# A change to a kernel

A Trainium2 kernel in Tile. Each change is traced through the code before it is run; then its result is given, and at the end why.

## The inputs

From the reference program:

~~~python
D_MODEL = 1024
BATCH = 1
SEQ = 1024
DEPTH = 1
MEM_LEN = 256
ROPE_THETA = 10000.0
EPS = 1e-6
Q_BLOCK = 128
DSA_HEADS = 8
DSA_HEAD_DIM = 64
IDX_HEADS = 8
IDX_DIM = 64
TOPK_MAX = 256
MLA_HEADS = 8
MLA_NOPE = 64
MLA_ROPE = 32
MLA_QK = MLA_NOPE + MLA_ROPE
MLA_V = 64
MLA_Q_RANK = 256
MLA_KV_RANK = 128
MEM_HEADS = 4
MEM_HEAD_DIM = 64
N_GROUPS = 4
EXPERTS_PER_GROUP = 4
N_EXPERTS = N_GROUPS * EXPERTS_PER_GROUP
TOPK_IN_GROUP = 2
D_EXPERT = 256
DSA_WIDTH = DSA_HEADS * DSA_HEAD_DIM
MLA_WIDTH = MLA_HEADS * MLA_V
IN_SIZES = (DSA_WIDTH, DSA_HEAD_DIM, DSA_HEAD_DIM, IDX_HEADS * IDX_DIM, IDX_DIM, IDX_HEADS,
            MLA_Q_RANK, MLA_KV_RANK, MLA_ROPE, D_MODEL, D_MODEL)
IN_OFFSETS = tuple(int(v) for v in np.cumsum(IN_SIZES)[:-1])
N_IN = int(sum(IN_SIZES))
kernel_name = 'hybrid_dsa_mla_hmoe_block'
~~~

The reference program's inputs, by name, type and shape:

~~~text
x: float32 [1, 1024, 1024]
mem: float32 [1, 256, 1024]
positions: int32 [1, 1024]
attn_norm_g: float32 [1, 1024]
w_in: float32 [1, 1024, 3688]
dsa_q_norm_g: float32 [1, 64]
dsa_k_norm_g: float32 [1, 64]
mla_cq_norm_g: float32 [1, 256]
mla_ckv_norm_g: float32 [1, 128]
mla_w_uq: float32 [1, 256, 768]
mla_w_ukv: float32 [1, 128, 1024]
mla_q_norm_g: float32 [1, 96]
mla_k_norm_g: float32 [1, 96]
w_branch_dsa: float32 [1, 512, 1024]
w_branch_mla: float32 [1, 512, 1024]
w_out: float32 [1, 1024, 1024]
mem_x_norm_g: float32 [1, 1024]
mem_norm_g: float32 [1, 1024]
mem_w_q: float32 [1, 1024, 256]
mem_w_kv: float32 [1, 1024, 512]
mem_q_norm_g: float32 [1, 64]
mem_k_norm_g: float32 [1, 64]
mem_w_o: float32 [1, 256, 1024]
moe_norm_g: float32 [1, 1024]
moe_w_group: float32 [1, 1024, 4]
moe_w_expert: float32 [1, 1024, 16]
moe_expert_bias: float32 [1, 16]
moe_w_gate: float32 [1, 16, 1024, 256]
moe_w_up: float32 [1, 16, 1024, 256]
moe_w_down: float32 [1, 16, 256, 1024]
~~~

## The kernel

This version passes the check below. Parts that the changes do not touch are left out, as marked.

~~~python
import math
from contextlib import ExitStack, nullcontext
from itertools import islice
import concourse.bass as bass
import concourse.tile as tile
from concourse import mybir
from concourse.bass import ds
F32 = mybir.dt.float32
F32R = mybir.dt.float32r
BF16 = mybir.dt.bfloat16
I32 = mybir.dt.int32
AF = mybir.ActivationFunctionType
OP = mybir.AluOpType
AX = mybir.AxisListType
PSUM = bass.MemoryType.PSUM
DRAM = bass.MemoryType.DRAM
S, D, T, KD = 1024, 1024, 8, 8
EPS = 1e-6
NEG = -float(2.0 ** 100)
NE = 16
EXP = 1280
ORDER_ = (0, 1, 15, 2, 8, 3, 9, 4, 10, 5, 11, 6, 12, 7, 13, 14)
LEAD_AT = 4
EARLY = 4
# ... lines 25 to 31 stand in the diff
        V, G = nc.vector, nc.gpsimd
        til = lambda sh, nm, dt=F32: rt.tile(sh, dt, name=nm)
        self.til = til
        self.lg = til([128, T, 20], "lg")
        self.bias = K.row('moe_expert_bias', 0, 16, "e_bias", rt)
        self.iot = til([128, 16], "iot_f")
        ioti = til([128, 16], "iot_i", I32)
        G.iota(ioti, pattern=[[1, 16]], base=0, channel_multiplier=0)
# ... lines 40 to 42 left out
        G.iota(toki, pattern=[[128, T]], base=-S, channel_multiplier=1)
        G.tensor_copy(rows[:, :, D + 3], toki)
        G.memset(rows[:, :, D + 4:ROW], 0.0)
# ... lines 46 to 49 left out
        self.U = til([128, 128], "U", BF16)
        G.tensor_scalar(self.U, K.tri, 0.0, None, op0=OP.is_lt)
        self.onesb = til([128, 128], "onesb", BF16)
        G.memset(self.onesb, 1.0)
        self.base = til([128, T + 1, 16], "base")
        G.tensor_scalar(self.base[:, 0], self.iot, float(EXP), None, op0=OP.mult)
        self.lift = til([128, 16], "lift")
        G.tensor_copy(self.lift, self.base[:, 0])
# ... lines 58 to 60 left out
    def step(self, t):
        for a, b in self.GROUPS:
# ... lines 63 to 67 left out
    def pump(self, n):
        while self.todo and n and not self.hold:
            n -= 1
            r = next(self.todo[0], 1)
            if r == 1:
                self.todo.pop(0)
            self.hold = r == 2 and n < 10 ** 5
    def group(self, t0, t1):
        K, til0 = self.K, self.til
        nc = K.nc
# ... lines 78 to 86 stand in the diff
        mx, m2 = til([128, n], "mx"), til([128, n], "m2")
        eq = til([128, n, 4], "eq")
        def first_max(src, o):
            V.tensor_reduce(mx, src, AX.X, OP.max)
            yield
            V.tensor_tensor(eq, src, bc(mx), op=OP.is_equal)
            yield
            V.tensor_mul(eq, eq, w4)
            yield
            V.tensor_reduce(m2, eq, AX.X, OP.max)
            yield
            V.tensor_tensor(o, eq, bc(m2), op=OP.is_equal)
            yield
        both = til([128, n, 2, 16], "both")
        A.activation(both[:, :, 0, :], l16, AF.Exp, scale=-1.0)
        og = til([128, n, 4], "og")
        yield from first_max(l4, og)
# ... lines 104 to 107 left out
        yield
        V.reciprocal(both[:, :, 0, :], both[:, :, 0, :])
        yield
        V.tensor_add(both[:, :, 1, :], both[:, :, 0, :], self.bias[:, None, :].to_broadcast([128, n, 16]))
        yield
        pr = til([128, n, 2, 4, 4], "pr")
        ab = til([128, n, 2, 4], "ab")
        for z in (1, 0):
            V.tensor_mul(pr[:, :, z], both[:, :, z].rearrange("p t (g j) -> p t g j", g=4), og[:, :, :, None].to_broadcast([128, n, 4, 4]))
            yield
        for z in (1, 0):
            V.tensor_reduce(ab[:, :, z], pr[:, :, z].rearrange("p t g j -> p t j g"), AX.X, OP.add)
            yield
# ... lines 121 to 123 left out
        for z in range(2):
            yield from first_max(bg, o[:, :, z])
            if z == 0:
                V.scalar_tensor_tensor(bg, o[:, :, 0], -3.0e38, bg, op0=OP.mult, op1=OP.add)
            V.tensor_mul(oc[:, :, z].rearrange("p t (g j) -> p t g j", g=4), og[:, :, :, None].to_broadcast([128, n, 4, 4]), o[:, :, z][:, :, None, :].to_broadcast([128, n, 4, 4]))
            yield
        sel = til([128, n, 16], "sel", BF16)
        V.tensor_add(sel, oc[:, :, 0], oc[:, :, 1])
        selr = sel.rearrange("p t e -> p (t e)")
        yield 2
        w = n * 16
        pre = K.tp()
        nc.tensor.matmul(pre[:, 128:128 + w], self.onesb, selr, start=True, stop=True)
        nc.tensor.matmul(pre[:, 0:w], self.U, selr, start=True, stop=True)
        yield
        tmp4, tmp1 = til([128, n, 2, 4], "tmp4"), til([128, n, 16], "tmp1")
        V.tensor_mul(tmp4, o, ag[:, :, None, :].to_broadcast([128, n, 2, 4]))
        yield
        V.tensor_reduce(a_, tmp4, AX.X, OP.add)
        yield
        pg, den = til([128, n], "pg"), til([128, n], "den")
        V.tensor_reduce(pg, dg, AX.X, OP.add)
        yield
        V.tensor_reduce(den, a_, AX.X, OP.add)
        yield
        V.tensor_mul(den, den, pg)
        V.tensor_mul(tmp1, oc[:, :, 0], self.iot[:, None, :].to_broadcast([128, n, 16]))
        yield
        V.reciprocal(den, den)
        V.tensor_reduce(self.rows[:, t0:t1, D + 2], tmp1, AX.X, OP.add)
        yield
        V.tensor_mul(self.rows[:, t0:t1, D:D + 2], a_, bc(den, 2))
        yield
        pos, tmp, pc, ix = til([128, n, 16], "pos"), til([128, n, 2, 16], "tmp16"), til([128, n, 2], "pc"), til([128, n, 2], "ix", I32)
        V.tensor_add(self.base[:, t0 + 1], self.base[:, t0], pre[:, 128:144])
        yield
        V.tensor_add(pos, pre[:, 0:w].rearrange("p (t e) -> p t e", e=16), self.base[:, t0:t1])
        yield
        V.tensor_mul(tmp, oc, pos[:, :, None, :].to_broadcast([128, n, 2, 16]))
        yield
        V.tensor_reduce(pc, tmp, AX.X, OP.add)
        yield
        self.last_ix = V.tensor_copy(ix, pc)
        yield
        for t in range(n):
            for z in range(2):
                q = nc.gpsimd.indirect_dma_start(out=K.d_xs[:], out_offset=bass.IndirectOffsetOnAxis(ap=ix[:, t, z:z + 1], axis=0), in_=self.rows[:, t0 + t], in_offset=None)
                for p in self.puts:
                    K.tc.declare_no_dep(q.ins, p.ins, reason="other rows of the table")
                self.puts.append(q)
                if t0 >= EARLY:
                    self.late.append(q)
        for t in range(1, n):
            V.tensor_add(self.base[:, t0 + t + 1], self.base[:, t0 + t], pre[:, 128 + 16 * t:144 + 16 * t])
        if t1 == LEAD_AT:
            self.lead()
        if t1 == EARLY:
            V.tensor_tensor(self.base[:, t1], self.base[:, t1], self.lift, op=OP.max)
    def lead(self):
        V, til = self.K.nc.vector, self.til
        key, m, num = til([128, 16], "lkey"), til([128, 1], "lmx"), til([128, 16], "lnum")
        own, e = til([128, 2, 16], "lown"), til([128, 2], "le")
        V.tensor_sub(key, self.base[:, LEAD_AT], self.base[:, 0])
        V.scalar_tensor_tensor(key, key, 16.0, self.w16, op0=OP.mult, op1=OP.add)
# ... lines 188 to 198 left out
    def places(self, lp):
        nc = self.K.nc
        V, G = nc.vector, nc.gpsimd
        til = lambda sh, nm, dt=F32: lp.tile(sh, dt, name=nm)
        key, cnt = til([128, 16], "key"), self.til([128, 16], "cnt")
        V.tensor_sub(cnt, self.base[:, T], self.base[:, 0])
        V.scalar_tensor_tensor(key, cnt, 16.0, self.w16, op0=OP.mult, op1=OP.add)
        V.tensor_scalar(key[:, 0:1], key[:, 0:1], 131072.0, None, op0=OP.add)
        V.scalar_tensor_tensor(key, self.shift, 65536.0, key, op0=OP.mult, op1=OP.add)
        gt, oh, ex = (til([128, 16, 16], nm) for nm in ("gt", "oh", "ex"))
        rank, v, nb = til([128, 16], "rank"), til([1, 2, 16], "ex_s"), self.nb
        V.tensor_tensor(gt, key[:, None, :].to_broadcast([128, 16, 16]), key[:, :, None].to_broadcast([128, 16, 16]), op=OP.is_gt)
        V.tensor_reduce(rank, gt, AX.X, OP.add)
        V.tensor_tensor(oh, rank[:, None, :].to_broadcast([128, 16, 16]), self.iot[:, :, None].to_broadcast([128, 16, 16]), op=OP.is_equal)
        V.tensor_mul(ex, oh, self.iot[:, None, :].to_broadcast([128, 16, 16]))
# ... lines 214 to 216 left out
        V.tensor_mul(ex[0:1], oh[0:1], cnt[0:1, None, :].to_broadcast([1, 16, 16]))
# ... lines 218 to 224 left out
        V.tensor_scalar(cbi, cbi, 7, None, op0=OP.logical_shift_right)
        V.tensor_copy(cb, cbi)
        V.tensor_sub(cb, cb, room[:, 1])
        V.tensor_tensor(v[:, 1], v[:, 1], room[:, 0], op=OP.is_gt)
        V.tensor_mul(cb, cb, v[:, 1])
        V.tensor_copy(nb[:, 32:48], cb)
        V.tensor_reduce(cb[:, 0:1], cb, AX.X, OP.add)
# ... lines 232 to 238 stand in the diff
        V, A, G = nc.vector, nc.scalar, nc.gpsimd
        g = mc.tile([128, 2, KD], F32, name="g_cols")
        for i, nm in enumerate(('mem_x_norm_g', 'moe_norm_g')):
            nc.sync.dma_start(g[:, i], I[nm][0].rearrange("(k p) -> p k", p=128))
        u.wq = []
        for k0 in range(0, KD, 2):
            raw = K.wraw.tile([128, 512], F32, name="wr")
            hi, lo = wq.tile([128, 512], F32R, name="mwh", bufs=4), wq.tile([128, 512], F32R, name="mwl", bufs=4)
            for i in range(2):
                h, k = slice(i * 256, i * 256 + 256), k0 + i
                nc.sync.dma_start(raw[:, h], I['mem_w_q'][0, k * 128:(k + 1) * 128, :])
                K.split_g(hi[:, h], lo[:, h], raw[:, h], g[:, 0, k:k + 1])
                u.wq.append((hi[:, h], lo[:, h]))
        raw = K.wraw.tile([128, 512], F32, name="wr")
        wr = raw[:, 0:160].rearrange("p (k n) -> p k n", k=KD)
        nc.sync.dma_start(wr[:, :, 0:4], I['moe_w_group'][0].rearrange("(k p) n -> p k n", p=128))
        nc.sync.dma_start(wr[:, :, 4:20], I['moe_w_expert'][0].rearrange("(k p) n -> p k n", p=128))
        V.tensor_mul(wr, wr, g[:, 1, :, None].to_broadcast([128, KD, 20]))
        u.wr = mc.tile([128, KD, 40], F32R, name="w_router")
        K.split(u.wr[:, :, 0:20], u.wr[:, :, 20:40], wr)
        u.two = mc.tile([40, 20], F32, name="two")
# ... lines 260 to 266 stand in the diff
        u.kst = mc.tile([128, 2, 2, 256], F32R, name="mkst2")
        nc.sync.dma_start(u.kst.bitcast(F32), K.d_memk.bitcast(F32))
        u.half = mc.tile([128, 2], F32, name="half1")
        G.memset(u.half, 0.0)
        for e in range(2):
            G.memset(u.half[64 * e:64 * e + 64, e:e + 1], 1.0)
        u.ap = cl.enter_context(K.tc.tile_pool(name="ma", bufs=2))
        u.junk = lambda: u.ap.tile([128, 2, 256], F32, name="mq_sq", bufs=1)
# ... lines 275 to 283 stand in the diff
        if i % 2 == 1 and 0 <= i - 1 < T:
            u.A((i - 1) // 2)
        if i in (3, 4):
            u.om_router(i % 2)
        u.route.pump(3)
    def om_router(u, j):
        K, nc = u.K, u.K.nc
        ps = K.acc()[:, 0:20]
        for h in range(2):
            q = K.tp()
            raw = K.wraw.tile([128, 512], F32, name="wr")
            nc.sync.dma_start(raw, K.I['mem_w_o'][0, j * 128:j * 128 + 128, h * 512:h * 512 + 512])
            for i in range(4):
                nc.tensor.transpose(q[:, i * 128:i * 128 + 128], raw[:, i * 128:i * 128 + 128], K.ident)
            t = u.junk().rearrange("p a b -> p (a b)")
            nc.scalar.activation(t, q, AF.Copy)
# ... lines 300 to 302 left out
    def A(u, p):
        K, nc = u.K, u.K.nc
        xT = u.quarter(p)
        ms = u.d['ms', p] = u.ap.tile([128, 2], F32, name="mms")
        for i in range(2):
            t = 2 * p + i
            nc.scalar.activation(u.ap.tile([128, D], BF16, name="mjunk", bufs=1), u.x[:, t, 0:D], AF.Square, scale=1.0 / 32, accum_out=ms[:, i:i + 1])
# ... lines 310 to 316 left out
    def B(u, p):
        K, nc, V = u.K, u.K.nc, u.K.nc.vector
        xT = u.d.pop(('xT', p))
        ps = K.acc().rearrange("p (j s) -> p j s", j=2)
        for j in range(2):
            c = slice(j * 128, j * 128 + 128)
# ... lines 323 to 327 left out
        for k in range(KD):
            for i in range(2):
                nc.tensor.matmul(r, u.wr[:, k], xT[i][:, k], start=k + i == 0, stop=k + i == KD)
        rs = u.ap.tile([40, 256], F32, name="mr", bufs=1)
        nc.scalar.activation(rs, r, AF.Copy)
        u.d['r', p] = rs
        sq = u.junk()
        nc.scalar.activation(sq, ps, AF.Square, scale=0.125)
# ... lines 336 to 340 left out
        V.tensor_scalar(e, u.d.pop(('ms', p)), EPS, EPS, op0=OP.add, op1=OP.mult)
        v, sc = u.ap.tile([128, 8], F32, name="mmv"), u.ap.tile([128, 8], F32, name="msc")
        V.tensor_tensor(v.rearrange("p (i h) -> p i h", i=2), q.rearrange("p (i h) -> p i h", i=2), e[:, :, None].to_broadcast([128, 2, 4]), op=OP.add)
        y = K.rsqrt(v, (128, 8), eps=False)
# ... lines 345 to 347 left out
    def C(u, t):
        K, nc, V = u.K, u.K.nc, u.K.nc.vector
# ... lines 350 to 352 left out
        s_ = slice(i * 128, i * 128 + 128)
        sp = K.sps().rearrange("p a (b k) -> p (a b) k", b=2)
        for h in range(4):
            j, r = h % 2, slice(64 * (h // 2), 64 * (h // 2) + 64)
            kh, kl = u.kst[r, 0, j], u.kst[r, 1, j]
            K.mm3(sp[:, h], (hi[r, j, s_], lo[r, j, s_]), (kh, kl), True, True)
        mx, rs = u.ap.tile([128, 4], F32, name="mmx"), u.ap.tile([128, 4], F32, name="mrs")
        V.tensor_reduce(mx, sp, AX.X, OP.max)
        V.scalar_tensor_tensor(mx, mx, -1.0, sc, op0=OP.mult, op1=OP.mult)
        P = Pst[:, i]
# ... lines 363 to 369 stand in the diff
            p, rs = t // 2, u.d.pop(('r', t // 2))
            ps = K.acc()[:, 0:40]
            for i in range(2):
                nc.tensor.matmul(ps[:, 20 * i:20 * i + 20], rs[:, i * 128:i * 128 + 128], u.two, start=True, stop=True)
            nc.scalar.activation(u.route.lg[:, 2 * p:2 * p + 2, :], ps.rearrange("p (t n) -> p t n", t=2), AF.Copy)
        _, _, _, Pst, Tst = u.d['q', t // 2]
        P, PT = Pst[:, t % 2], Tst[:, t % 2]
        for j in range(2):
            q = K.tp()
            for e in range(2):
                for kb in range(2):
                    o = (2 * e + kb) * 128
                    nc.tensor.transpose(q[:, o:o + 128], P[:, 2 * e + j, kb * 128:kb * 128 + 128], K.ident)
# ... lines 383 to 385 left out
            else:
                nc.scalar.activation(PT[:, j], q, AF.Copy)
    def E(u, t):
        K, nc, V = u.K, u.K.nc, u.K.nc.vector
        tk = lambda t: slice(t * 128, (t + 1) * 128)
        if t == 0:
            u.wo = K.wcols(K.I['mem_w_o'][0], 2, (0, 1024))
        PT = u.d['q', t // 2][4][:, t % 2]
        o = K.acc()[:, 0:256]
        for j in range(2):
# ... lines 396 to 402 stand in the diff
            for j in range(2):
# ... lines 404 to 422 stand in the diff
        om = u.d.pop(('om', t))
        for j in range(2):
            K.mm3(ps, (om[:, 0, j * 128:j * 128 + 128], om[:, 1, j * 128:j * 128 + 128]), (u.wor[:, j, 0], u.wor[:, j, 1]), j == 0, j == 1)
        lg, y = u.route.lg[:, t], u.d.pop(('y', t))
        nc.vector.tensor_add(lg, lg, ps)
        nc.vector.tensor_scalar(lg, lg, y, None, op0=OP.mult)
        u.route.step(t)
class Hybrid:
    def __init__(self, ctx, tc, I, out, dbg=None, upto=99):
        self.ctx, self.tc, self.nc, self.I, self.out = ctx, tc, tc.nc, I, out
        self.dbg, self.upto = dbg, upto
    def dump(self, name, ap):
        if self.dbg is not None and name in self.dbg:
            self.nc.sync.dma_start(self.dbg[name], ap)
    def row(self, name, off, n, tname, pool=None):
        t = (pool or self.cst).tile([128, n], F32, name=tname)
        src = self.I[name]
        self.nc.sync.dma_start(t, bass.AP(tensor=src.tensor, offset=src.offset + off, ap=[[0, 128], [1, n]]))
        return t
    def split(self, hi, lo, src):
        self.nc.scalar.activation(hi, src, AF.Copy)
        self.nc.vector.tensor_sub(lo, src, hi.bitcast(F32))
    def split_pool(self, hi, lo, src):
        self.nc.scalar.activation(hi, src, AF.Copy)
        self.nc.gpsimd.tensor_sub(lo, src, hi.bitcast(F32))
    def split_g(self, hi, lo, src, g):
        self.nc.scalar.activation(hi, src, AF.Copy, scale=g)
        self.nc.vector.scalar_tensor_tensor(lo, src, g, hi.bitcast(F32), op0=OP.mult, op1=OP.subtract)
    def mm3(self, out, a, b, start, stop):
        mm = self.nc.tensor.matmul
# ... lines 453 to 461 stand in the diff
        return y
    def wpiece(self, srcs, width, pool=None, g=None, dve=False):
        wraw, wp = pool or (self.wraw, self.wp)
        raw = wraw.tile([128, 512], F32, name="wr")
        for ap, o in srcs:
            self.nc.sync.dma_start(raw[:, o:o + ap.shape[-1]], ap)
        hi = wp.tile([128, 512], F32R, name="wh")
        lo = wp.tile([128, 512], F32R, name="wl")
        if g is not None:
            self.split_g(hi[:, :width], lo[:, :width], raw[:, :width], g)
        else:
            (self.split if dve else self.split_pool)(hi[:, :width], lo[:, :width], raw[:, :width])
# ... lines 474 to 485 left out
    def rope_to(self, out, x, C, Sn, H, half, t1, t2, n_out_bcast=False):
        nc = self.nc
        nc.vector.tensor_mul(t1, x, C)
        nc.vector.tensor_mul(t2[:, :, 0:half], x[:, :, half:2 * half], Sn[:, :, 0:half])
        nc.vector.tensor_mul(t2[:, :, half:2 * half], x[:, :, 0:half], Sn[:, :, half:2 * half])
        nc.vector.tensor_add(out, t1, t2)
    def rms_rows(self, xt, grow, xn, hi, lo):
        nc = self.nc
        ss = self.sm.tile([128, 1], F32, name="ss1")
        nc.scalar.activation(xn, xt, AF.Square, scale=1.0 / 32, accum_out=ss)
        rs = self.rsqrt(ss, (128, 1))
        nc.vector.scalar_tensor_tensor(xn, xt, rs, grow, op0=OP.mult, op1=OP.mult)
        if hi is not None:
            self.transpose_rows(xn, hi, lo)
    def transpose_rows(self, xn, hi, lo):
        for h in range(2):
            p = self.tp().rearrange("p (a b) -> p a b", a=4)
            for i in range(4):
                k = 4 * h + i
                self.nc.tensor.transpose(p[:, i, :], xn[:, k * 128:(k + 1) * 128], self.ident)
            self.split(hi[:, 4 * h:4 * h + 4], lo[:, 4 * h:4 * h + 4], p)
    def build(self):
        tc, nc, ctx = self.tc, self.nc, self.ctx
        self.cst = ctx.enter_context(tc.tile_pool(name="cst", bufs=1))
        self.sm = ctx.enter_context(tc.tile_pool(name="sm", bufs=4))
# ... lines 511 to 535 left out
    def consts(self):
# ... lines 537 to 539 left out
        nc.gpsimd.iota(jp, pattern=[[1, 128]], base=0, channel_multiplier=-1)
# ... lines 541 to 552 left out
    def tables(self, pool):
        nc, I = self.nc, self.I
        G = nc.gpsimd
        pi = pool.tile([128, T], I32, name="pos_i")
        p = I['positions']
        nc.sync.dma_start(pi, bass.AP(tensor=p.tensor, offset=p.offset, ap=[[1, 128], [128, T]]))
        inv = self.row('inv_freq', 0, 32, "inv", pool)
        gq = self.row('dsa_q_norm_g', 0, 64, "g_q", pool)
        nc.vector.tensor_scalar_mul(gq, gq, -0.125)
        gk = self.row('dsa_k_norm_g', 0, 64, "g_k", pool)
        mq = self.row('mla_q_norm_g', 64, 32, "g_mq", pool)
        mk = self.row('mla_k_norm_g', 64, 32, "g_mk", pool)
# ... lines 565 to 568 left out
        nc.vector.tensor_mul(ang, pf[:, :, None].to_broadcast([128, T, 32]), inv[:, None, :].to_broadcast([128, T, 32]))
# ... lines 570 to 579 left out
        C = pool.tile([128, T, 2, 32], F32, name="tC")
# ... lines 581 to 584 left out
        nc.scalar.activation(Sn[:, :, 0, :], ang, AF.Sin, scale=-1.0)
        nc.vector.scalar_tensor_tensor(k, ang, -1.0, ang, op0=OP.mult, op1=OP.max)
        nc.scalar.activation(C[:, :, 0, :], k, AF.Sin, bias=hpi, scale=-1.0)
        nc.scalar.activation(C[:, :, 1, :], C[:, :, 0, :], AF.Copy)
        halves = lambda a: a.rearrange("p t (a b) -> p t a b", a=2)
        def put(dst, o, tab):
            w = math.prod(tab.shape[2:])
            nc.sync.dma_start(dst.rearrange("(t p) c -> p t c", p=128)[:, :, o:o + w], tab if len(tab.shape) == 3 else tab.rearrange("p t a b -> p t (a b)"))
        def scaled(E, g, c_, s_, n, name):
# ... lines 594 to 596 left out
            for a in range(2):
                E.tensor_mul(co[:, :, a, :], c_[:, :, a, :], gb[:, None, a, :].to_broadcast([128, T, n]))
                E.tensor_mul(so[:, :, a, :], s_[:, :, a, :], gb[:, None, 1 - a, :].to_broadcast([128, T, n]))
            return tab
        C16, S16 = C[:, :, :, 0:32:2], Sn[:, :, :, 0:32:2]
        put(self.d_tab, 0, scaled(G, gk, C, Sn, 32, "tab"))
        put(self.d_tab, 128, C)
# ... lines 604 to 606 left out
        put(self.d_tabq, 0, scaled(G, gq, C, Sn, 32, "tab"))
    def rope_on(self, E, out, x, C, Sn, half, t1, t2, A=None):
        E.tensor_mul(t1, x, C)
        E.tensor_mul(t2[:, :, 0:half], x[:, :, half:2 * half], Sn[:, :, 0:half])
        E.tensor_mul(t2[:, :, half:2 * half], x[:, :, 0:half], Sn[:, :, half:2 * half])
        (A or E).tensor_add(out, t1, t2)
    def prep(self):
        tc, nc, I = self.tc, self.nc, self.I
        V, A, G = nc.vector, nc.scalar, nc.gpsimd
        c = ExitStack()
        self.psum(c, "ps1", 2, 2, 2)
        self.wraw = c.enter_context(tc.tile_pool(name="wraw", bufs=4))
        self.wp = c.enter_context(tc.tile_pool(name="wp", bufs=10))
# ... lines 620 to 627 left out
        W = I['w_in'][0]
        tk = lambda t: slice(t * 128, (t + 1) * 128)
# ... lines 630 to 643 left out
        def project(ws, n, t):
# ... lines 645 to 648 left out
            A.activation(ev, ps[:, :n], AF.Copy)
# ... lines 650 to 654 left out
        class Stats:
            def __init__(u):
                u.d = {}
            def __call__(u, i):
                if i not in u.d:
                    u.d[i] = self.sm.tile([128, 17], F32, name="ms")
# ... lines 661 to 663 left out
        xp = c2.enter_context(tc.tile_pool(name="xp", bufs=1, side="right"))
        kp = c2.enter_context(tc.tile_pool(name="kp", bufs=2, side="right"))
        xt = {}
        def load_x(t):
            xt[t] = xp.tile([128, D], F32, name="xt", bufs=3)
            (nc.sync if t < 3 else nc.gpsimd).dma_start(xt[t], I['x'][0, tk(t), :])
        load_x(0)
        grow = self.row('attn_norm_g', 0, D, "grow", xp)
        load_x(1)
        ckv_row = self.row('mla_ckv_norm_g', 0, 128, "ckv_row", hp)
        cq_row = self.row('mla_cq_norm_g', 0, 256, "cq_row", hp)
        ms = Stats()
        ev, st2, cTs, kvb = {}, {}, {}, {}
        xj = xp.tile([128, D], BF16, name="xj", bufs=1)
        def square_x(t):
            A.activation(xj, xt[t], AF.Square, scale=1.0 / 32, accum_out=ms(t)[:, 0:1])
        A.activation(xj[:, 0:128], self.ident, AF.Square)
        square_x(0)
        for i in range(T + 7):
            if i + 1 < T:
                square_x(i + 1)
            y = self.rsqrt(ms(i)[:, 0:11], (128, 11))
            if i < T:
                xn = xp.tile([128, D], F32, name="xn", bufs=2)
                V.scalar_tensor_tensor(xn, xt[i], y[:, 0:1], grow, op0=OP.mult, op1=OP.mult)
                self.transpose_rows(xn, hT[0][:, :, tk(i)], hT[1][:, :, tk(i)])
                if i + 2 < T:
                    load_x(i + 2)
            if i == 0:
# ... lines 693 to 697 left out
                ukv = [self.wpiece([(I['mla_w_ukv'][0, :, j * 512:(j + 1) * 512], 0)], 512) for j in range(2)]
            t = i - 1
            if 0 <= t < T:
                e = ev[t] = project(ws, n, t)
                nxt = ms(i + 2)
                jk = s2()
                A.activation(jk[:, 0:64], e[:, 0:64], AF.Square, scale=0.125, accum_out=nxt[:, 1:2])
                A.activation(jk[:, 64:192], e[:, 200:328], AF.Square, scale=128.0 ** -0.5, accum_out=nxt[:, 2:3])
                sk = self.sm.tile([128, 1], F32, name="sskpe", bufs=6)
                A.activation(jk[:, 192:224], e[:, 328:360], AF.Square, scale=96.0 ** -0.5, accum_out=sk)
                st2[t] = sk
            t = i - 3
            if 0 <= t < T:
                e = ev.pop(t)
# ... lines 712 to 719 left out
                t1 = kp.tile([128, 2, 64], F32, name="kt1")
# ... lines 721 to 723 left out
                self.rope_on(G, kd[:, :, 0, :], x2, TC, TS, 32, t1, t2)
                A.activation(kd[:, :, 1, :], kd[:, :, 0, :], AF.Copy)
# ... lines 726 to 741 left out
            if 0 <= t < T:
                nxt = ms(i + 2)
                cT = cTs.pop(t)
# ... lines 745 to 748 left out
                A.activation(kv, pu.rearrange("p j (h d) -> p (j h) d", h=4), AF.Copy)
                jk = s2().rearrange("p (h d) -> p h d", h=8)
                A.activation(jk, kv[:, :, 0:64], AF.Square, scale=96.0 ** -0.5)
# ... lines 752 to 754 left out
            if 0 <= t < T:
                kv = kvb.pop(t)
                nc.sync.dma_start(self.d_mv[tk(t)], kv[:, :, 64:128])
                kb = kp.tile([128, 8, 96], F32, name="kb")
                G.tensor_mul(kb[:, :, 0:64], kv[:, :, 0:64], y[:, 3:11, None].to_broadcast([128, 8, 64]))
                G.tensor_mul(kb[:, :, 64:96], st2[t][1].to_broadcast([128, 8, 32]), y[:, 3:11, None].to_broadcast([128, 8, 32]))
# ... lines 761 to 776 left out
        for i in range(2, T + 2):
# ... lines 778 to 780 left out
            if 2 <= t < T:
                e = ev.pop(t).rearrange("p (h d) -> p h d", h=8)
                tb = tabs(t)
                t1 = s2().rearrange("p (h d) -> p h d", h=8)
                t2 = s2().rearrange("p (h d) -> p h d", h=8)
                dup = qp.tile([128, 1024], F32, name="dup", bufs=1).rearrange("p (h a d) -> p h a d", h=8, a=2)
                C = tb[:, 128:192][:, None, :].to_broadcast([128, 8, 64])
                Sn = tb[:, 192:256][:, None, :].to_broadcast([128, 8, 64])
                self.rope_on(V, dup[:, :, 0, :], e, C, Sn, 32, t1, t2, G)
                A.activation(dup[:, :, 1, :], dup[:, :, 0, :], AF.Copy)
# ... lines 791 to 793 left out
            if 2 <= t < T:
                qst = qsts.pop(t)
# ... lines 796 to 818 left out
        g1 = self.row('mem_q_norm_g', 0, 64, "g_mq2", mkp)
        g2 = self.row('mem_k_norm_g', 0, 64, "g_mk2", mkp)
        G.tensor_mul(gqk, g1, g2)
        g_m = mkp.tile([128, KD], F32, name="g_m")
        nc.sync.dma_start(g_m, I['mem_norm_g'][0].rearrange("(k p) -> p k", p=128))
        ms = self.sm.tile([128, 17], F32, name="ms")
        for b in range(2):
            m_ = mkp.tile([128, D], F32, name="mrow")
            nc.gpsimd.dma_start(m_, I['mem'][0, tk(b), :])
            A.activation(s2().bitcast(BF16), m_, AF.Square, scale=1.0 / 32, accum_out=ms[:, b:b + 1])
            self.transpose_rows(m_, mh[0][:, :, tk(b)], mh[1][:, :, tk(b)])
        ym = mkp.tile([128, 2], F32, name="mem_y")
        V.tensor_copy(ym, self.rsqrt(ms[:, 0:2], (128, 2)))
        for cols, o in (((1224, 1480), 0), ((0, 512), 256)):
            ws, n = chunk([cols], (self.wraw, up) if o == 0 else None)
            for t in range(T):
                at = -20 + 8 * t if o == 0 else 20 + 3 * t
                with tc.issue_after(score_mm[min(at, 47)] if at >= 0 else score_mm[-1]) if at >= 0 else ExitStack():
# ... lines 837 to 843 left out
        steps = self.topk(tkp, sc, off, [hp.tile([128, S], F32, name=nm) for nm in ("ik_hi", "ik_lo")], s2)
        with tc.issue_after(last_sc.ins):
            next(steps)
        def queries(c2):
            ms = Stats()
            qe, raw = {}, {}
# ... lines 850 to 852 left out
            uq = [self.wpiece([(I['mla_w_uq'][0, k * 128:(k + 1) * 128, j * 384:(j + 1) * 384], 0)], 384, pool=(self.wraw, up)) for k in range(2) for j in range(2)]
            for i in range(T + 6):
                nxt = ms(i + 2)
                y = self.rsqrt(ms(i)[:, 0:17], (128, 17)) if i > 1 else None
                t = i - 2
                if 0 <= t < T:
                    e = raw.pop(t)
# ... lines 860 to 868 left out
                    t1, t2, qn = (half().rearrange("p (h d) -> p h d", h=8) for _ in range(3))
                    G.tensor_mul(qn, e[:, 256:768].rearrange("p (h d) -> p h d", h=8), y[:, 9:17, None].to_broadcast([128, 8, 64]))
                    C = tb[:, 0:64][:, None, :].to_broadcast([128, 8, 64])
                    Sn = tb[:, 64:128][:, None, :].to_broadcast([128, 8, 64])
                    self.rope_on(V if t % 2 else G, qn, qn, C, Sn, 32, t1, t2, G)
                    nc.sync.dma_start(self.d_q[tk(t)], qn)
                t = i - 3
                if 0 <= t < T:
                    cT = cTs.pop(t)
                    q_ = qe[t] = qp.tile([128, 8, 96], F32, name="qe", bufs=4)
                    qj = q_.rearrange("p (j h) d -> p j (h d)", j=2)
                    for j in range(2):
# ... lines 881 to 884 left out
                        A.activation(qj[:, j], pu, AF.Copy)
                    jk = qp.tile([128, 768], F32, name="jq", bufs=1).rearrange("p (h d) -> p h d", h=8)
                    A.activation(jk, q_, AF.Square, scale=96.0 ** -0.5)
                    V.tensor_reduce(nxt[:, 1:9], jk, AX.X, OP.add)
                t = i - 5
                if 0 <= t < T:
                    q_ = qe.pop(t)
                    tb = qp.tile([128, 64], F32, name="tabm")
                    nc.sync.dma_start(tb, self.d_tabq[tk(t), 128:192])
                    G.tensor_mul(q_, q_, y[:, 1:9, None].to_broadcast([128, 8, 96]))
                    mC = tb[:, 0:32][:, None, :].to_broadcast([128, 8, 32])
                    mS = tb[:, 32:64][:, None, :].to_broadcast([128, 8, 32])
# ... lines 897 to 899 left out
                if i < T:
                    e = raw[i] = qp.tile([128, 768], F32, name="qraw")
                    nc.sync.dma_start(e, self.d_raw[tk(i), :])
                    A.activation(half()[:, 0:256], e[:, 0:256], AF.Square, scale=1.0 / 16, accum_out=nxt[:, 0:1])
                    jk = half().rearrange("p (h d) -> p h d", h=8)
                    A.activation(jk, e[:, 256:768].rearrange("p (h d) -> p h d", h=8), AF.Square, scale=0.125)
                    V.tensor_reduce(nxt[:, 9:17], jk, AX.X, OP.add)
                yield
        def gates(c0, side=None):
            a = 1640 + 512 * c0
            ws, n = chunk([(a, a + 512)])
            for f in range(4):
                fs = slice(f * 128, (f + 1) * 128)
# ... lines 913 to 934 left out
        self.E = self.cE.enter_context(tc.tile_pool(name="ae", bufs=2, side="right"))
# ... lines 936 to 959 left out
    def memory_kv(self, mh, gqk, g_m, ym, s2):
        tc, nc, I = self.tc, self.nc, self.I
        V, A, G = nc.vector, nc.scalar, nc.gpsimd
# ... lines 963 to 968 left out
        ms = self.sm.tile([128, 17], F32, name="ms")
# ... lines 970 to 1004 left out
    def topk(self, wk, sc, off, spare, s2):
        nc = self.nc
        V, A = nc.vector, nc.scalar
# ... lines 1008 to 1018 left out
        V.tensor_tensor(bits, ones, bits, op=OP.logical_shift_left)
# ... lines 1020 to 1030 left out
        V.tensor_tensor(cur, cur, sgn, op=OP.bitwise_xor)
# ... lines 1032 to 1048 left out
        V.tensor_tensor(cur, cur, sgn, op=OP.bitwise_xor)
        V.tensor_scalar(m, cur, 31, 1, op0=OP.arith_shift_right, op1=OP.logical_shift_right)
        V.tensor_tensor(b, cur, m, op=OP.bitwise_xor)
        nc.gpsimd.tensor_tensor(b, b, bits[:, 0:1].to_broadcast([128, nb]), op=OP.add)
        V.tensor_scalar(m, b, 31, 1, op0=OP.arith_shift_right, op1=OP.logical_shift_right)
        V.tensor_tensor(b, b, m, op=OP.bitwise_xor)
        for i, t in enumerate(B):
            count(i, t)
        V.tensor_scalar(m, cnt, 256.0, None, op0=OP.is_ge)
# ... lines 1058 to 1063 left out
        for i, t in enumerate(B):
# ... lines 1065 to 1071 left out
            pre = spare[1][:, :Wd]
# ... lines 1073 to 1081 left out
    def pair_inputs(self, j, pool):
        nc, E = self.nc, self.E
        if j == 0:
            self.g96 = {}
            for k_, nm in (("q", 'mla_q_norm_g'), ("k", 'mla_k_norm_g')):
                g = self.g96[k_] = E.tile([96, 1], F32, name="g96" + k_, bufs=1)
                src = self.I[nm]
# ... lines 1089 to 1092 left out
        def heads_T(src, h, k_):
# ... lines 1094 to 1097 left out
            for b in range(2):
# ... lines 1099 to 1104 left out
                else:
                    raw = pool.tile([96, 512], F32, name="hT_raw", bufs=2)
# ... lines 1107 to 1120 left out
    def attention(self):
        tc, nc, I = self.tc, self.nc, self.I
        with ExitStack() as c:
# ... lines 1124 to 1126 left out
            P = lambda: ap.tile([128, 1024], F32, name="P", bufs=8)
# ... lines 1128 to 1136 left out
            class MLA:
# ... lines 1138 to 1166 left out
                def s1(u):
# ... lines 1168 to 1172 left out
                    def tr(kb):
                        p = self.tp().rearrange("p (k b q) -> p k b q", k=2, b=2)
                        for i in range(2):
                            for b in range(2):
                                src = zero if b == 0 and kb + i == 2 * u.J + 1 else u.Pt[b][:, (kb + i) * 128:(kb + i + 1) * 128]
# ... lines 1178 to 1230 left out
            class DSA:
                def __init__(u, t, par, st):
                    u.t, u.par, u.st = t, par, st
                def s0(u):
# ... lines 1235 to 1245 left out
                    for i in range(4):
# ... lines 1247 to 1253 left out
                        nc.vector.tensor_tensor_reduce(out=pv, in0=sp[:, 0:nch, 0:w], in1=mrow.rearrange("p (a b) -> p a b", a=nch),
                                                       scale=1.0, scalar=3e38, op0=OP.add, op1=OP.min, accum_out=low[:, i:i + 1])
# ... lines 1256 to 1334 left out
    def branch_inputs(self):
        tc, nc, I = self.tc, self.nc, self.I
        self.cE.close()
        self.cw, self.co = ExitStack(), ExitStack()
        self.wraw = self.cw.enter_context(tc.tile_pool(name="wraw2", bufs=4, side="right"))
# ... lines 1340 to 1343 left out
            def tile(u, sh, dt, name):
                i = u.n[name] = u.n.get(name, -1) + 1
                return (wy if i >= 32 or i % 8 < 2 else wx).tile(sh, dt, name=name)
# ... lines 1347 to 1352 left out
                st = self.wraw.tile([128, 512], F32, name="wr")
# ... lines 1354 to 1359 left out
    def merge(self):
        tc, nc, I = self.tc, self.nc, self.I
# ... lines 1362 to 1365 left out
        rt = self.ctx.enter_context(tc.tile_pool(name="rt", bufs=1))
# ... lines 1367 to 1400 left out
        mc = c2.enter_context(tc.tile_pool(name="mc", bufs=1, side="right"))
# ... lines 1402 to 1423 left out
    def moe(self, route):
        tc, nc, I = self.tc, self.nc, self.I
        V, G, A = nc.vector, nc.gpsimd, nc.scalar
# ... lines 1427 to 1430 left out
        right = lambda nm: c.enter_context(tc.tile_pool(name=nm, bufs=1, side="right"))
        e01, e2, e3, e4 = (left(nm) for nm in ("e01", "e2", "e3", "e4"))
        ra, ry, rx, r1, r2, r3 = (right(nm) for nm in ("ra", "ry", "rx", "r1", "r2", "r3"))
        rt = route.rt
# ... lines 1435 to 1439 left out
        def rows_in(n, ex, r, xg, early=False):
            at = slice(ex, ex + 1) if isinstance(ex, int) else ds(ex, 1)
# ... lines 1442 to 1480 left out
        def gate_up_in(m, ex, h):
            if m:
                raw = r2.tile([128, 2, 4, 256], F32, name="gu_raw", bufs=2)
                raw = [raw[:, z] for z in range(2)]
            else:
                raw = [ra.tile([128, D], F32, name="dn_raw", bufs=2).rearrange("p (c f) -> p c f", c=4) for _ in range(2)]
# ... lines 1487 to 1489 left out
        def gate_up(m, ex, halves, E=V, raws=None):
            ws = []
            for h in halves:
                raw = raws[h] if raws else gate_up_in(m, ex, h)
# ... lines 1494 to 1499 left out
        def down(i, ex, E=G):
            dn = []
            for f in range(2):
                raw = ra.tile([128, D], F32, name="dn_raw", bufs=2)
# ... lines 1504 to 1619 left out
        with ExitStack() as c:
# ... lines 1621 to 1625 left out
            with tc.If(nov > 0):
                zero = op.tile([128, ROW], F32, name="o_zero")
                G.memset(zero, 0.0)
                row, part = op.tile([128, 16], F32, name="o_row"), op.tile([128, 16], I32, name="o_row_i")
# ... lines 1630 to 1632 left out
                for a, b, room in runs:
                    r = room // 128
                    with tc.For_i(a, b, 1) as s_:
                        ne = nc.values_load(nb[0:1, ds(s_ + 32, 1)], min_val=0, max_val=9 - r)
                        ex = nc.values_load(nb[0:1, ds(s_ + 16, 1)], min_val=0, max_val=NE - 1)
                        with tc.For_i(0, ne, 1) as k:
                            ix, it, iw = op.tile([128, 1], I32, name="oix"), op.tile([128, 1], I32, name="oit"), op.tile([128, 1], F32, name="oiw")
                            at, f, num = op.tile([128, 2], F32, name="oat"), op.tile([128, 4], F32, name="of"), route.cnt[:, ds(ex, 1)]
# ... lines 1641 to 1648 left out
                            w0, w1, e0, t0 = (g0[:, D + i:D + i + 1] for i in range(4))
# ... lines 1650 to 1690 left out
def kernel(**inputs):
# ... lines 1692 to 1695 left out
    arrays, I = {}, {}
    given = {n: np.ascontiguousarray(inputs[n]) for n in ORDER}
    given['inv_freq'] = inv_freq()
    for name, a in given.items():
        arrays[f"in_{name}_dram"] = a
        I[name] = nc.dram_tensor(f"in_{name}_dram", a.shape, mybir.dt.from_np(a.dtype), kind="ExternalInput").ap()
# ... lines 1702 to 1707 left out
~~~

## The check

Each version is built for the chip and then run in the instruction-level simulator with its race detector on. The run must end, and the outputs must be finite and agree with the reference within bounds. A version can fail by a data race, a semaphore race, a deadlock, NaN or inf, wrong values, a read of memory that it has not written, or a refusal by the build. The simulator fills memory that was never written with NaN and refuses most reads of bytes that still belong to an earlier tile. Tile gives a tile its slot at its first write; tiles of one tag take their slots in the order in which the code first writes them, while other ready work may be reordered; a deadlock over slots is found when the kernel is built. The race detector takes semaphore waits and drains, with what follows from them, as order. Queue order serves between TensorE's matmuls and transposes, except in the row-tile case below; on another engine it does not order a compute instruction's write after an earlier compute instruction's read, whatever the distance. It also counts as data races, when nothing orders them, two engines on one PSUM bank and 32-partition quadrant, reads included; two matmuls from different row tiles of one tiling mode into one bank and quadrant; and two Pool instructions in which different Q7 cores both read or both write the same 16 partitions, the cores being counted from each operand's start partition. A wait on an engine's compute instruction covers its earlier compute instructions. Most reads of SBUF or PSUM bytes last written under another tensor's name are refused, padding included.

## Change 1, to the kernel above

~~~diff
--- before.py
+++ after.py
@@ -25,7 +25,7 @@
 ROW = D + 8
 ROOM = 2 * (256,) + 2 * (224,) + 2 * (192,) + 2 * (160,) + 5 * (128,) + 3 * (96,)
 class Route:
-    GROUPS = ((0, 2), (2, 4), (4, 6), (6, 8))
+    GROUPS = ((0, 4), (4, 8))
     def __init__(self, K, rt, rows):
         self.K, self.rt = K, rt
         nc = K.nc
@@ -78,9 +78,7 @@
         V, G, A = nc.vector, nc.gpsimd, nc.scalar
         n = t1 - t0
         def til(sh, nm, dt=F32):
-            a = list(sh).index(n, 1)
-            t = self.rt.tile([*sh[:a], 2, *sh[a + 1:]], dt, name=nm, bufs=2)
-            return t[(slice(None),) * a + (slice(0, n),)]
+            return self.rt.tile(sh, dt, name=nm)
         l4, l16 = self.lg[:, t0:t1, 0:4], self.lg[:, t0:t1, 4:20]
         bc = lambda a, m=4: a[:, :, None].to_broadcast([128, n, m])
         w4 = self.w4[:, None, :].to_broadcast([128, n, 4])
@@ -232,7 +230,8 @@
         V.tensor_copy(nb[:, 48:49], cb[:, 0:1])
         return nb
 class Memory:
-    STEPS = T + 11
+    E_AT = (8, 8, 9, 9, 10, 11, 12, 13)
+    STEPS = T + 9
     def __init__(u, K, x, mc, wq, quarter, route, cl):
         u.K, u.x, u.mc, u.quarter, u.route, u.cl = K, x, mc, quarter, route, cl
         nc, I = K.nc, K.I
@@ -260,7 +259,12 @@
         G.memset(u.two, 0.0)
         for e in range(2):
             G.tensor_add(u.two, u.two, K.ident[0:40, 20 * e:20 * e + 20])
-        u.g_o = K.row('moe_norm_g', 0, D, "g_o", mc)
+        u.g_o = mc.tile([128, D], F32, name="g_o")
+        for h in range(2):
+            raw = K.wraw.tile([128, 512], F32, name="wr")
+            src = I['moe_norm_g']
+            nc.sync.dma_start(raw, bass.AP(tensor=src.tensor, offset=src.offset + 512 * h, ap=[[0, 128], [1, 512]]))
+            G.tensor_copy(u.g_o.rearrange("p (c i) -> p c i", c=8)[:, :, 64 * h:64 * h + 64], raw.rearrange("p (i c) -> p c i", c=8))
         u.wor, u.wr0 = mc.tile([128, 2, 2, 20], F32R, name="w_o_router"), wr
         u.vz = mc.tile([128, 2, 2, 192], F32, name="mvz2")
         nc.sync.dma_start(u.vz, K.d_memv)
@@ -275,9 +279,11 @@
         u.d = {}
     def step(u, i):
         u.route.hold = False
-        for f, t, n in ((u.G, i - 10, T), (u.D, i - 5, T), (u.C, i - 4, T), (u.E, i - 8, T), (u.F, i - 9, T)):
-            if 0 <= t < n:
-                f(t)
+        at = lambda lag: [t for t in range(T) if u.E_AT[t] + lag == i]
+        for f, ts in ((u.G, at(2)), (u.D, [i - 5]), (u.C, [i - 4]), (u.E, at(0)), (u.F, at(1))):
+            for t in ts:
+                if 0 <= t < T:
+                    f(t)
             u.route.pump(3)
         if i % 2 == 1 and 0 <= i - 3 < T:
             u.B((i - 3) // 2)
@@ -363,7 +369,8 @@
         for h in range(4):
             nc.scalar.activation(P[:, h], sp[:, h], AF.Exp, bias=mx[:, h:h + 1], scale=sc[:, h:h + 1], accum_out=rs[:, h:h + 1])
         V.reciprocal(rs, rs)
-        nc.gpsimd.tensor_mul(P, P, rs[:, :, None].to_broadcast([128, 4, 256]))
+        for h in range(4):
+            nc.scalar.activation(P[:, h], P[:, h], AF.Copy, scale=rs[:, h:h + 1])
     def D(u, t):
         K, nc = u.K, u.K.nc
         if t % 2 == 0:
@@ -396,7 +403,7 @@
             for e in range(2):
                 for kb in range(2):
                     nc.tensor.matmul(o[:, tk(j)], u.vz[:, kb, j, 64 * e:64 * e + 128], PT[:, j, 2 * e + kb], start=e == 0 and kb == 0, stop=e == 1 and kb == 1)
-        om = u.d['om', t] = u.ap.tile([128, 2, 256], F32R, name="om", bufs=3)
+        om = u.d['om', t] = u.ap.tile([128, 2, 256], F32R, name="om", bufs=4)
         K.split(om[:, 0], om[:, 1], o)
         for n in range(2):
             ps = K.acc()
@@ -404,19 +411,17 @@
                 K.mm3(ps, (om[:, 0, tk(j)], om[:, 1, tk(j)]), u.wo[j][n], j == 0, j == 1)
             xs = u.x[:, t, n * 512:(n + 1) * 512]
             V.tensor_add(xs, ps, xs)
-        ms = u.d['ms2', t] = u.ap.tile([128, 1], F32, name="mms2")
+        ms = u.d['ms2', t] = u.ap.tile([128, 1], F32, name="mms2", bufs=5)
         nc.scalar.activation(u.ap.tile([128, D], BF16, name="mjunk", bufs=1), u.x[:, t, 0:D], AF.Square, scale=1.0 / 32, accum_out=ms)
         nc.scalar.dma_start(K.out[0, tk(t), :], u.x[:, t, 0:D])
     def F(u, t):
         K, nc = u.K, u.K.nc
-        y = u.d['y', t] = u.ap.tile([128, 1], F32, name="my2", bufs=3)
-        nc.vector.tensor_copy(y, K.rsqrt(u.d.pop(('ms2', t)), (128, 1)))
+        y = u.d['y', t] = u.ap.tile([128, 1], F32, name="my2", bufs=5)
+        K.rsqrt(u.d.pop(('ms2', t)), (128, 1), out=y)
         xn = u.ap.tile([128, D], F32, name="mxn", bufs=1)
         for h in range(2):
-            m = slice(h * 512, h * 512 + 512)
-            nc.scalar.activation(xn[:, m], u.x[:, t, m], AF.Copy, scale=y)
-        nat = lambda v: v.rearrange("p (i c) -> p c i", c=8)
-        nc.vector.tensor_mul(u.x[:, t, 0:D].rearrange("p (c i) -> p c i", c=8), nat(xn), nat(u.g_o))
+            nc.scalar.activation(xn.rearrange("p (c i) -> p c i", c=8)[:, :, 64 * h:64 * h + 64], u.x[:, t, 512 * h:512 * h + 512].rearrange("p (i c) -> p c i", c=8), AF.Copy, scale=y)
+        nc.vector.tensor_mul(u.x[:, t, 0:D], xn, u.g_o)
     def G(u, t):
         K, nc = u.K, u.K.nc
         ps = K.acc()[:, 0:20]
@@ -453,9 +458,9 @@
         mm(out, a[0], b[0], start=start, stop=False)
         mm(out, a[0], b[1], start=False, stop=False)
         mm(out, a[1], b[0], start=False, stop=stop)
-    def rsqrt(self, v, shape, eps=True):
+    def rsqrt(self, v, shape, eps=True, out=None):
         nc, n = self.nc, shape[-1]
-        y = self.sm.tile([128, 17], F32, name="rq_y")[:, :n]
+        y = self.sm.tile([128, 17], F32, name="rq_y")[:, :n] if out is None else out
         if eps:
             nc.gpsimd.tensor_scalar(v, v, EPS, None, op0=OP.add)
         nc.gpsimd.tensor_tensor(y, v, self.mhalf.to_broadcast([128, n]), op=OP.pow)
~~~

### Trace

1. The diff, in order.
 - `Route.GROUPS`: four pairs of token tiles become (0,4) and (4,8), so n goes from 2 to 4 in `group`.
 - `til` in `group`: `bufs=2` tiles padded to 2 become single-slot tiles of pool `rt`, at n=4.
 - `Memory.E_AT` and `STEPS` set the step counts.
 - `u.g_o`: a permuted gain row, built through two `wr` tiles.
 - `step`: a new timetable for G, E and F.
 - `C`: the normalisation of P moves from Pool to four ScalarE instructions.
 - `om` 3 to 4 slots, `mms2` to 5, `my2` 3 to 5.
 - `F`: `rsqrt` writes y directly; the permutation moves into the activation.
 - `rsqrt`: an `out` argument.

2. Timetable. D(t) runs at i=t+5, so at 5..12. E runs at 8,8,9,9,10,11,12,13. E(0) and E(1) at 8 follow D(1) at 6; E(3) at 9 follows D(3) at 8; E(7) at 13 follows D(7) at 12. F(7) is at 14 and G(7) at 15, within 17 steps (0..16). Each E is no later than the old t+8, so the `q` tuples are not held longer. Closed.

3. Could `om` run short? E(0..3) leave four live after i=9. At i=10 the loop calls G first: G(0) and G(1) pop two, then E(4) takes one. At i=11, G(2) and G(3) pop before E(5). Four slots suffice. `mms2`: at i=9, E(2) and E(3) write before F(0) and F(1) read, four live against five. `my2`: at i=10, G(0), G(1) consume before F(2), F(3) write. No slot cycle arises here.

4. `g_o`. The destination view is `"p (c i) -> p c i"` sliced to [128,8,64]; the source `"p (i c) -> p c i"` of 512 columns is [128,8,64]. Element 512h+8i+c lands at c*128+64h+i. Both halves write all 1024 columns, c from 0 to 7 and i from 0 to 127. The DMA with a zero partition step has a source that repeats, which the Trainium skill's DMA page permits. GpSimd touches SBUF only. The two `wr` tiles join a four-slot tag whose slot for `u.wr0` stays in use; the two are released by their copies. Nothing printed makes either wait on `wr0`.

5. `F`. The activation reads `x[512h+8i+c]` and writes `xn` at c*128+64h+i, shape [128,8,64] on both sides. The multiply with `u.g_o` in the same order gives x in the old (c i) order, so the transposed input of the experts is unchanged. `y` is [128,1], written by the Pool `pow` under the name `my2`, then read as scale by ScalarE, with Tile's wait between. The output DMA of x comes earlier in program order, and the overwrite waits on it.

6. `C`. `P[:, h]` is scaled in place by `rs[:, h:h + 1]` after `V.reciprocal(rs, rs)`. Four SBUF instructions on ScalarE with an [128,1] scale are legal, and values match the old Pool product. Tile places the same-engine waits. Closed.

7. `til` in `group`: 2 slots of n=2 against 1 slot of n=4 is the same byte count, so no space growth. `pump` works on `self.todo[0]` until it ends, so the second group starts after the first is fully written. `ix` is reused once the eight scatters of the first group have read it; they depend on nothing of the second group. No cycle.

8. PSUM in `group`: w = 64. The ones product fills `pre[:, 128:192]`, the U product `pre[:, 0:64]`, both in one bank. The second start clears bits only, per the Trainium skill's PSUM page, and neither accumulates, so the data stand.

9. Do the running bases exist when `pos` reads them? For t0=0, n=4 the order is: `V.tensor_add(self.base[:, t0 + 1], self.base[:, t0], pre[:, 128:144])`, which writes base[1]. Then `V.tensor_add(pos, pre[:, 0:w]..., self.base[:, t0:t1])`, which reads base[0], base[1], base[2], base[3]. The remaining writes stand after the scatter loop: `for t in range(1, n): V.tensor_add(self.base[:, t0 + t + 1], ...)`, giving base[2] at t=1, base[3] at t=2, base[4] at t=3.

10. Under the old n=2 the read was base[0:2], both written: base[0] by the constructor, base[1] just above. The late loop then only prepared base[2] for the next group. With n=4, base[2] and base[3] are read before any printed line writes them. The constructor's printed write is `self.base[:, 0]` alone, and `lift` copies that same row. Could a later write be moved ahead? Program order makes it a write after the read, so Tile holds it behind. Lines 58 to 60 are left out; nothing printed suggests that they fill `base`.

11. Follow the values. Columns 32:64 of `base` for the first group are either never written, hence NaN, or bytes of a tile of an earlier pool, whose read is refused. If NaN and the read were let through, `V.tensor_mul(tmp, oc, pos...)` would make 0*NaN = NaN, the reduction would give NaN in `pc` for tiles 2 and 3, and `ix` would become a meaningless row index for the scatter into `d_xs`. For the second group, base[6] and base[7] are read the same way. Even filled with some constant, these rows would give wrong places.

12. Weighing. The timetable, slots, permutation and in-place scaling close. The read of `self.base[:, t0:t1]` with only the first two rows written is certain on every schedule and comes at the first group. The build has no printed reason to refuse. The forecast is that the simulator stops at the `pos` addition on a read of bytes that this tile has not written; a report as NaN is the nearby alternative.

Verdict before the run: it reads memory that it has not written, or goes out of bounds (chance of passing: 4 in 100).

### Result

The version read memory that it had not written, or went out of bounds.

~~~text
RuntimeError: Attempt to read data for sbuf tensor base_9696 (id: 1620) accessed memory that's potentially conflicting with
  - wr_4510 (line 470, 
~~~

## Trying a fix

Steps 9 to 11 found it: `base_9696` (id 1620) is the tile read, and its unwritten rows still belong to `wr_4510`; line 470 goes with `wr_4510`, where the message is cut. The repair must write every running base before `pos` reads `self.base[:, t0:t1]`.

~~~diff
--- before.py
+++ after.py
@@ -154,5 +154,6 @@
         yield
         pos, tmp, pc, ix = til([128, n, 16], "pos"), til([128, n, 2, 16], "tmp16"), til([128, n, 2], "pc"), til([128, n, 2], "ix", I32)
-        V.tensor_add(self.base[:, t0 + 1], self.base[:, t0], pre[:, 128:144])
+        for t in range(n):
+            V.tensor_add(self.base[:, t0 + t + 1], self.base[:, t0 + t], pre[:, 128 + 16 * t:144 + 16 * t])
         yield
         V.tensor_add(pos, pre[:, 0:w].rearrange("p (t e) -> p t e", e=16), self.base[:, t0:t1])
@@ -172,6 +173,4 @@
                 if t0 >= EARLY:
                     self.late.append(q)
-        for t in range(1, n):
-            V.tensor_add(self.base[:, t0 + t + 1], self.base[:, t0 + t], pre[:, 128 + 16 * t:144 + 16 * t])
         if t1 == LEAD_AT:
             self.lead()
~~~

All four additions now stand before `pos`, so base[0:4] and base[4:8] are written when read. The lift of base[4] still follows its write and precedes the second group. No tile, slot or yield is added, and the last read of `pre` comes earlier. The remaining risk is a fault in the new timetable or the left-out lines that the stopped run hid; the build already accepted the slots. Chance of passing: 88 in 100.

The patched version passed the check.

The run confirms that the refused read is gone; it was not run on a chip. The patch cures the fault: each row is written before it is read, and the change stays whole. "must write every running base" is too wide: `pos` reads up to base[t1 - 1], so base[t1] may be written later. The patch moves the addition into base[t1] ahead of `pos` as well, which the fault did not require.

## Why change 1 failed

The deciding rule comes from the check's text: most reads of SBUF or PSUM bytes last written under another tensor's name are refused. Before the change, n = 2 made `self.base[:, t0:t1]` two rows, both written before the `pos` addition; the loop after the scatters wrote only base[t0 + 2], which that group's `pos` does not read. A chip would be harmed too (not run): by the code, stale bytes would enter the scatter's row indices for the third and fourth token tiles of a group.

The trace in hindsight. The forecast was right, and by the real cause. Steps 9 and 10 decided it, by listing which rows of `base` exist when `pos` is formed; of step 11's two branches, the bytes of an earlier tile are what the message shows. Step 4 uses the letter i in two senses: it runs to 63 in element 512h+8i+c and to 127 in the unsliced view `"p (c i) -> p c i"`; its count of 1024 columns holds. Step 10 could not see lines 58 to 60 and said only that nothing printed suggests that they fill `base`; the refused read agrees with that.

To carry over. When a group size grows in code that keeps a running prefix, list for the new size which prefix rows are written before the first slice read, since a write placed after that read can be harmless at size 2 and too late at size 4.
